# A change to a kernel

A Trainium2 kernel in Tile. Each change is traced through the code before it is run; then its result is given, and at the end why.

## The inputs

From the reference program:

~~~python
D_MODEL = 1024
BATCH = 1
SEQ = 1024
DEPTH = 1
D_MIX = D_MODEL
D_SGU = D_MIX // 2
SGU_GROUPS = 4
SGU_GROUP_DIM = D_SGU // SGU_GROUPS
CHUNK = 128
N_HEADS = 8
HEAD_DIM = (D_MIX - D_SGU) // N_HEADS
N_KV_HEADS = 2
GQA_GROUP = N_HEADS // N_KV_HEADS
ROT_DIM = HEAD_DIM // 4
ROPE_THETA = 500000.0
IDX_HEADS = 8
IDX_DIM = 64
TOPK_MAX = 256
Q_BLOCK = 128
D_FF = 4 * D_MODEL
EPS = 1e-6
COL_SIZES = (D_SGU, D_SGU,
             N_HEADS * HEAD_DIM,
             N_KV_HEADS * HEAD_DIM,
             N_KV_HEADS * HEAD_DIM,
             IDX_HEADS * IDX_DIM,
             IDX_DIM,
             IDX_HEADS)
D_IN = sum(COL_SIZES)
_first_inputs = first_inputs
_narrow_inputs = first_inputs
RWKV_WIDTH = D_MODEL // 2
RWKV_HEAD = 64
RWKV_HEADS = RWKV_WIDTH // RWKV_HEAD
DECAY_LORA = 64
AAA_LORA = 64
GATE_LORA = 128
LNX_EPS = 64e-5
DECAY_SCALE = math.exp(-0.5)
SSM_WIDTH = D_MODEL // 2
SSM_GROUP = 16
SSM_GROUPS = SSM_WIDTH // SSM_GROUP
SSM_STATE = 64
def setup_inputs(seed=0):
    out = dict(first_inputs(seed))
    for name, value in second_inputs(seed + 1).items():
        if name != "x":
            out[name + "_2"] = value
    return out
def setup_inputs(seed=0):
    import zlib
    import numpy as np
    out = dict(_drawn_inputs(seed))
    spreads = {}
    factors = {}
    for name, (base, spread) in spreads.items():
        noise = np.random.default_rng([zlib.crc32(name.encode()), seed]).standard_normal(out[name].shape)
        drawn = base * np.exp(spread * noise) if base else spread * noise
        out[name] = __import__('jax').numpy.asarray(drawn.astype(out[name].dtype))
    for name, factor in factors.items():
        out[name] = (out[name] * factor).astype(out[name].dtype)
    return out
~~~

## The kernel

This version passes the check below. Parts that the changes do not touch are left out, as marked.

~~~python
import math
from contextlib import ExitStack
from itertools import zip_longest
import concourse.bass as bass
import concourse.tile as tile
from concourse import mybir
F32 = mybir.dt.float32
F32R = mybir.dt.float32r
I32 = mybir.dt.int32
F16 = mybir.dt.float16
U8 = mybir.dt.uint8
AF = mybir.ActivationFunctionType
OP = mybir.AluOpType
AX = mybir.AxisListType
PSUM = bass.MemoryType.PSUM
# ... lines 16 to 19 left out
P = 128
# ... lines 21 to 29 left out
class Kernel:
    def __init__(self, ctx, tc, I, out):
        self.ctx, self.tc, self.nc, self.I, self.out = ctx, tc, tc.nc, I, out
# ... lines 33 to 41 left out
    def split(self, hi, lo, src, engine=None):
        with self.urgent():
            self.nc.scalar.copy(hi, src)
# ... lines 45 to 92 left out
    def stage_cols(self, t, name, rows, queue):
        nc = self.nc
        r = 0
        for key, row in rows:
# ... lines 97 to 102 left out
        nc.scalar.copy(c, ps[:, :r])
        r = 0
        for key, row in rows:
# ... lines 106 to 110 left out
        row = self.rowp.tile([P, D], F32, name="row")
# ... lines 112 to 120 left out
    def expand(self, row, cols):
        nc = self.nc
        for a in range(2):
            ps = self.mm.tile([P, 512], F32, name="mm")
            for b in range(4):
                nc.tensor.matmul(ps[:, b * P:(b + 1) * P], cols[:, 4 * a + b:4 * a + b + 1].to_broadcast([P, P]),
                                 self.ident, start=True, stop=True)
            nc.scalar.copy(row[:, a * 512:(a + 1) * 512], ps)
    def token_major(self, w, kt, c0, n, aT, in_turn=False, before=iter(())):
        pss = [self.mm.tile([P, 512], F32, name="mm") for j in range(4)]
        def part(j, k, b):
            t = slice(j * P, (j + 1) * P)
# ... lines 133 to 172 left out
        nc, I = self.nc, self.I
# ... lines 174 to 207 left out
    def norm_T(self, rows, scale, bias=None, psums=("mm", "mm"), early=0, stops=(4,)):
# ... lines 209 to 222 left out
        for kt in range(8):
# ... lines 224 to 235 left out
            with self.urgent():
                if kt % 2 == 0:
                    nc.scalar.activation(f, ps, AF.Identity, scale=scale[:, kt:kt + 1], bias=bias[:, kt:kt + 1])
                    nc.scalar.copy(hi, f)
                    nc.vector.tensor_tensor(lo, f, hi.bitcast(F32), op=OP.subtract)
                else:
                    nc.vector.tensor_scalar(f, ps, scale[:, kt:kt + 1], bias[:, kt:kt + 1], op0=OP.mult, op1=OP.add)
                    nc.scalar.copy(hi, f)
                    nc.gpsimd.tensor_tensor(lo, f, hi.bitcast(F32), op=OP.subtract)
        yield ts
    def scaled_rows(self, tiles, src=None, rstd=None, out=None, scalar=False):
# ... lines 247 to 265 left out
                    c = self.rowp.tile([P, D], F32, name="row")
# ... lines 267 to 278 left out
        nc, I = self.nc, self.I
# ... lines 280 to 285 left out
        I = self.I
# ... lines 287 to 290 left out
        I = self.I
# ... lines 292 to 300 left out
    def rope_setup(self, tmp):
        nc, I = self.nc, self.I
# ... lines 303 to 305 left out
        pf = tmp.tile([8, P], F32, name="posf")
        nc.vector.tensor_copy(pf, pi)
        ps = self.tp.tile([P, 512], F32, name="tp")
        nc.tensor.transpose(ps[:, :8], pf, self.ident[:8, :8])
        posc = tmp.tile([P, 8], F32, name="posc")
        nc.scalar.copy(posc, ps[:, :8])
# ... lines 312 to 360 left out
        for j, name, add in ((2, "G1", 0.0), (3, None, 0.0), (4, "s2", 1.0), (5, "G2", 0.0)):
# ... lines 362 to 364 left out
    def mod_cols(self, name, m, add, c=slice(0, 8)):
# ... lines 366 to 368 left out
    def gain_part(self, k0, k1, ps):
        for _ in self.ada_part(1, k0, k1, ps):
            pass
        c = slice(k0, k1)
        self.mod_cols("s1", self.col["ada"][:, 8:16][:, c], 1.0, c)
    def sgu_setup(self, pool):
        nc, I = self.nc, self.I
# ... lines 376 to 383 left out
        nc.vector.tensor_tensor(v[:, 1], v[:, 0], lower[:, None, :].to_broadcast([P, 4, P]), op=OP.mult)
# ... lines 385 to 387 left out
        nc.scalar.copy(self.wsT.rearrange("p g s -> p (g s)"), ps)
        self.gv = pool.tile([P, 512], F32, name="gv")
        self.bcast_rows(self.gv, I["g_sgu_v"][0], 512)
    def proj(self, h, xn, name, before=iter(())):
# ... lines 392 to 396 left out
    def proj_out(self, h, name, pss):
# ... lines 398 to 410 left out
        for j in range(4):
# ... lines 412 to 414 left out
            if name == "q":
                nc.scalar.copy(qk[:, :512], ps)
                self.rope(tt, qk, 0, 8)
            elif name == "kvq":
                nc.scalar.copy(qk[:, 0:128], ps[:, 0:128])
                nc.scalar.copy(qk[:, 128:384], ps[:, 256:512])
                nc.scalar.copy(qk[:, 384:512], ps[:, 128:256])
                nc.sync.dma_start(self.v_d[tt], qk[:, 384:512])
                self.rope(tt, qk, 512, 6)
            else:
                nc.scalar.copy(qk[:, :320], ps[:, :320])
                nc.scalar.activation(self.wi[:, tt, :], ps[:, 320:328], AF.Copy, scale=8 ** -0.5)
                self.rope(tt, qk, 896, 5)
    def rope(self, tt, qk, c0, nh):
# ... lines 429 to 431 left out
        c = self.cos[:, tt, None].to_broadcast([P, nh, 2, 8])
        t = self.ropep.tile([P, 8, 2, 8], F32, name="rope")[:, :nh]
        for a in range(2):
            s = self.sin[:, tt, a, None, :].to_broadcast([P, nh, 8])
# ... lines 436 to 439 left out
    def sgu(self, h, zv, zu):
        nc = self.nc
        groups = [slice(g * P, (g + 1) * P) for g in range(4)]
# ... lines 443 to 465 left out
    def ki_stack(self, tts):
        nc = self.nc
        for tt in tts:
# ... lines 469 to 471 left out
            nc.scalar.copy(hl[:, 0:64], src[:, :64])
            nc.scalar.copy(hl[:, 64:128], src[:, :64])
# ... lines 474 to 478 left out
            nc.scalar.copy(self.kiT[:, :, tt // 4, tt % 4 * P:tt % 4 * P + P],
                           ps[:, :256].rearrange("p (a t) -> p a t", a=2))
    def kv_stack(self, tts):
        nc = self.nc
        for tt in tts:
# ... lines 484 to 489 left out
            nc.scalar.copy(h4[:, :, 0, 0, :], k3)
            nc.scalar.copy(h4[:, :, 0, 1, :], k3)
# ... lines 492 to 499 left out
            nc.scalar.copy(vhl[:, :, 0:64], v3)
            nc.gpsimd.tensor_tensor(vhl[:, :, 64:128], v3, vhl[:, :, 0:64].bitcast(F32), op=OP.subtract)
    def q_parts(self, tt, c0):
# ... lines 503 to 506 left out
        for a in range(2):
# ... lines 508 to 510 left out
            nc.scalar.copy(h4[:, :, 0, :], s3)
# ... lines 512 to 522 left out
    def index_score(self, tt):
# ... lines 524 to 527 left out
        if tt >= 2:
            q = self.q_stack(self.q_parts(tt, 640))
            for b in range((n + 511) // 512):
                w = min(512, n - b * 512)
                s = slice(b * 512, b * 512 + w)
# ... lines 533 to 554 left out
        V = self.nc.vector
# ... lines 556 to 564 left out
        V.tensor_scalar(t, cnt, 256.0, 1.0, op0=OP.is_ge, op1=OP.subtract)
# ... lines 566 to 574 left out
        before = count(thr, OP.is_gt)[0]
# ... lines 576 to 605 left out
    def attend_scores(self, tt, hp, q):
# ... lines 607 to 613 left out
        for h in (2 * hp, 2 * hp + 1):
# ... lines 615 to 617 left out
            for b in range(nb):
                s = slice(b * wk, (b + 1) * wk)
# ... lines 620 to 635 left out
    def attend_out(self, tt, hp, ps_, ybT):
# ... lines 637 to 640 left out
        for s0 in range(0, tt + 1, 2):
# ... lines 642 to 646 left out
            nc.scalar.copy(t[:, 0, :w], ps[:, :w])
# ... lines 648 to 653 left out
        nc.scalar.copy(t[0:64, :256], o[64:128, :])
        for g in range(2):
            s = slice(g * P, (g + 1) * P)
# ... lines 657 to 664 left out
        nc.scalar.copy(self.ssb[tt // 4][:, tt % 4:tt % 4 + 1], ps[:, 0:1])
# ... lines 666 to 669 left out
            t = self.rowp.tile([P, D], F32, name="row")
# ... lines 671 to 682 left out
    def mix_in(self, h, mT, ybT):
# ... lines 684 to 686 left out
        pr = getattr(self, name).tile([P, 512], F32, name=name)
        for j in range(4):
            nc.tensor.matmul(pr[:, j * P:(j + 1) * P], rb[:, j:j + 1].to_broadcast([P, P]), self.ident, start=True,
                             stop=True)
        for k in range(4):
            t = self.hT.tile([P, 2, 512], F32R, name="hT")
            f = self.sm.tile([P, 520], F32, name="sm")[:, :512]
            nc.vector.scalar_tensor_tensor(f, ybT[k], self.gob[:, k:k + 1], pr, op0=OP.mult, op1=OP.mult)
            with self.urgent():
                nc.scalar.copy(t[:, 0], f)
# ... lines 697 to 718 left out
    def residual(self, h, G, os, ss, src, sums=True):
# ... lines 720 to 736 left out
    def ffn(self, hT, w_up, w_down, blocks=range(8), acc=None, gain=None, weave=None, spare=None):
        nc = self.nc
        add = acc is not None
        acc = acc or []
        ss = G = None
        for fb in blocks:
# ... lines 743 to 758 left out
            def down(cb, jj):
                pss = [self.mm.tile([P, 512], F32, name="mm") for j in range(2)]
                for ks in ((0, 1, 2), (3,)):
                    for j in range(2):
                        t = slice((jj + j) * P, (jj + j + 1) * P)
                        for k in ks:
                            self.mm3(pss[j], (fT[k][0][:, t], fT[k][1][:, t]), ws[cb][k], k == 0, k == 3)
                for j in range(2):
# ... lines 767 to 769 left out
                    with self.urgent():
                        if fb == 0 and not add:
                            nc.scalar.copy(d, pss[j])
# ... lines 773 to 822 left out
        nc, I, tc = self.nc, self.I, self.tc
# ... lines 824 to 841 left out
                    rows = [self.rowp.tile([P, D], F32, name="row") for j in range(3)]
# ... lines 843 to 893 left out
                    rows = [self.rowp.tile([P, D], F32, name="row") for j in range(3)]
# ... lines 895 to 950 left out
        after = self.ffn(hT, I["w_ff1"][0], I["w_ff2"][0], gain="G2", weave=self.s5_steps(0))
# ... lines 952 to 971 left out
        after = self.ffn(hA, *w, range(7, 8), os, gain="nf")
# ... lines 973 to 1002 left out
    def in2_out(self, h, f, ps):
        nc = self.nc
        z = self.sm.tile([P, 520], F32, name="sm")
        if f < 14:
            zz = self.sm.tile([P, 520], F32, name="sm")[:, :512]
            nc.vector.tensor_copy(z[:, 0:1], self.carry[:, f:f + 1])
            nc.scalar.copy(z[:, 1:513], ps)
            nc.vector.tensor_copy(self.carry[:, f:f + 1], z[:, 512:513])
            nc.vector.tensor_tensor(zz, z[:, 0:512], ps, op=OP.subtract)
            nc.vector.scalar_tensor_tensor(zz, zz, self.mu[:, f:f + 1], ps, op0=OP.mult, op1=OP.add)
            nc.sync.dma_start(self.z_d[h][f // 4][:, f % 4, :], zz)
        elif f < 18:
            nc.scalar.copy(z[:, :512].rearrange("p (s n) -> p s n", s=8),
                           ps.rearrange("p (n s) -> p s n", s=8))
            nc.sync.dma_start(self.u_d[h][(f - 14) * P:(f - 13) * P], z[:, :512])
        else:
            nc.scalar.activation(z[:, :512], ps, AF.Sigmoid)
            nc.sync.dma_start(self.gate_d[f - 18][h], z[:, :512])
    def rwkv_setup(self):
        nc, I = self.nc, self.I
        c = self.rkc = self.pool("rkc")
        self.stp = self.pool("stp", 2)
        self.lora = c.tile([P, 512], F32, name="lora")
        nc.sync.dma_start(self.lora[0:64], I["w_decay_up_2"][0])
        nc.sync.dma_start(self.lora[64:128], I["w_aaa_up_2"][0])
        self.wgu = c.tile([P, 512], F32, name="wgu")
        nc.sync.dma_start(self.wgu, I["w_gate_up_2"][0])
        self.reset = c.tile([P, P], F32, name="reset")
        nc.vector.memset(self.reset, 1.0)
        nc.vector.memset(self.reset.rearrange("p (c t) -> p c t", t=64)[:, :, 0:1], 0.0)
        self.mask2 = c.tile([P, 2, 64], F32, name="mask2")
        nc.gpsimd.memset(self.mask2, 1.0)
        for ch in range(2):
            q = self.mask2[64 * ch:64 * ch + 64]
            for m in range(2):
                nc.gpsimd.affine_select(q[:, m, :], q[:, m, :], pattern=[[1, 64]],
                                        compare_op=OP.is_gt if m == 0 else OP.is_ge, fill=0.0, base=0,
                                        channel_multiplier=-1)
        self.ind = c.tile([P, 4, 8], F32, name="ind")
        nc.gpsimd.memset(self.ind, 0.0)
        self.blk = c.tile([P, P], F32, name="blk")
        nc.gpsimd.memset(self.blk, 0.0)
        for e in range(2):
            r = slice(64 * e, 64 * e + 64)
            nc.gpsimd.memset(self.blk[r, r], 1.0)
            for kt in range(4):
                nc.gpsimd.memset(self.ind[r, kt, 2 * kt + e:2 * kt + e + 1], 1.0)
        self.eye2 = c.tile([P, 64], F32, name="eye2")
        nc.vector.tensor_copy(self.eye2[0:64], self.ident[0:64, 0:64])
        nc.vector.tensor_copy(self.eye2[64:128], self.ident[64:128, 64:128])
        self.eye32 = c.tile([P, 8, 32], F32, name="eye32")
        nc.gpsimd.memset(self.eye32, 0.0)
        for g in range(4):
            nc.gpsimd.affine_select(self.eye32[32 * g:32 * g + 32], self.eye32[32 * g:32 * g + 32],
                                    pattern=[[-4, 8], [1, 32]], compare_op=OP.not_equal, fill=-1.0, base=-g,
                                    channel_multiplier=0)
        self.state = self.stp.tile([P, 4, 64], F32, name="state")
        nc.vector.memset(self.state, 0.0)
        self.lt_d = [self.dram.tile([32, 32, 32], F32, name=f"lt_d{t}") for t in range(8)]
        self.tt_d = [self.dram.tile([32, 8, 4, 32], F32, name=f"tt_d{t}") for t in range(8)]
    def rwkv_pools(self, st):
        self.rk = self.pool("rk", st=st)
        self.ew = self.pool("ew", 4, st=st)
        self.TT = self.rk.tile([P, 8, P], F32, name="TT")
        self.nc.vector.memset(self.TT, 0.0)
        self.TI = self.rk.tile([P, 8, 32], F32, name="TI")
        self.nc.vector.memset(self.TI, 0.0)
    def rwkv(self, tt):
        nc = self.nc
        rk = self.rk
        h, tok = tt // 4, slice(tt % 4 * P, tt % 4 * P + P)
        C = math.exp(-0.5)
        V = nc.vector
        def big(name):
            return rk.tile([P, 4, P], F32, name=name)
        def ew():
            return self.ew.tile([P, 4, P], F32, name="ew")
        def flat(t):
            return t.rearrange("p k t -> p (k t)")
        def heads(t):
            return flat(t).rearrange("p (h d) -> p h d", h=8)
        def ps512():
            return self.tp.tile([P, 512], F32, name="tp")
        def k4(t):
# ... lines 1087 to 1092 stand in the diff
            nc.sync.dma_start(dst, self.z_d[h][g][:, :, tok])
        for c in range(2):
            nc.sync.dma_start(zv[:, :, 64 - 64 * c:128 - 64 * c],
                              self.z_d[h][2][:, :, tok.start + 64 * c:tok.start + 64 * c + 64])
        nc.scalar.activation(zw[0:64, 0, :], zw[0:64, 0, :], AF.Tanh)
        nc.scalar.activation(zw[:, 1, :], zw[:, 1, :], AF.Sigmoid)
        pw, pa = ps512(), ps512()
        for kt in range(4):
            f = slice(kt * P, kt * P + P)
            nc.tensor.matmul(pw[:, f], self.lora[0:64, f], zw[0:64, 0, :], start=True, stop=True)
            nc.tensor.matmul(pa[:, f], self.lora[64:128, f], zw[64:128, 0, :], start=True, stop=True)
        sg, a = big("sg"), big("a")
        for kt in range(4):
            f = slice(kt * P, kt * P + P)
            nc.scalar.activation(sg[:, kt, :], pw[:, f], AF.Sigmoid, bias=self.w0[:, kt:kt + 1])
        for kt in range(4):
            f = slice(kt * P, kt * P + P)
            nc.scalar.activation(a[:, kt, :], pa[:, f], AF.Sigmoid, bias=self.a0[:, kt:kt + 1])
        A, Ai = big("A"), big("Ai")
        for kt in range(4):
            V.tensor_tensor_scan(A[:, kt, :], self.reset, sg[:, kt, :], 0.0, op0=OP.mult, op1=OP.add)
        V.tensor_tensor(sg, A, sg, op=OP.subtract)
        nc.scalar.activation(sg, sg, AF.Exp, scale=-C)
        nc.scalar.activation(Ai, A, AF.Exp, scale=C)
        nc.scalar.activation(A, A, AF.Exp, scale=-C)
        Ae = rk.tile([P, 4, 2], F32, name="Ae")
        V.tensor_copy(Ae, A.rearrange("p k (c t) -> p k c t", c=2)[:, :, :, 63])
        kk, sq = big("kk"), ew()
        V.tensor_tensor(kk, zk, bc(self.k_k), op=OP.mult)
        nc.scalar.activation(sq, kk, AF.Square)
        pss = ps512()
        for kt in range(4):
            nc.tensor.matmul(pss[:, :8], sq[:, kt, :], self.ind[:, kt, :], start=(kt == 0), stop=(kt == 3))
        inv = rk.tile([P, 8], F32, name="inv")
        V.tensor_scalar(inv, pss[:, :8], 1e-24, None, op0=OP.max)
        nc.gpsimd.tensor_tensor(inv, inv, self.mhalf[:, :8], op=OP.pow)
        pi = ps512()
        for i in range(8):
            nc.tensor.matmul(pi[64 * (i % 2):64 * (i % 2) + 64, i // 2 * P:i // 2 * P + P],
                             inv[:, i:i + 1].to_broadcast([P, 64]), self.ident, start=True, stop=True)
        V.tensor_tensor(kk, kk, k4(pi), op=OP.mult)
        PR = rk.tile([P, 2, 4, P], F32, name="PR")
        V.tensor_tensor(PR[:, 0], kk, sg, op=OP.mult)
        V.tensor_tensor(kk, kk, a, op=OP.mult)
        BK = rk.tile([P, 4, 4, 64], F32, name="BK")
        def c2(t):
            return t.rearrange("p k (c t) -> p k c t", c=2)
        V.tensor_tensor(BK[:, :, 0::3], c2(kk), c2(Ai), op=OP.mult)
        V.scalar_tensor_tensor(a, a, -1.0, bc(self.k_a), op0=OP.add, op1=OP.mult)
        V.scalar_tensor_tensor(a, a, 1.0, zk, op0=OP.add, op1=OP.mult)
        V.tensor_tensor(BK[:, :, 1:3], c2(a), c2(Ai), op=OP.mult)
        V.tensor_tensor(PR[:, 1], zr, A, op=OP.mult)
        MM = rk.tile([P, 8, 2, 2, 64], F32, name="MM")
        for hh in range(0, 8, 2):
            for e in range(2):
                r = slice(64 * e, 64 * e + 64)
                ps = ps512()[:, :256].rearrange("p (c a i) -> p c a i", c=2, a=2)
                for c in range(2):
                    nc.tensor.matmul(ps[:, c], BK[r, hh // 2, 2 * c:2 * c + 2, :].rearrange("p x t -> p (x t)"),
                                     PR[r, :, hh // 2, 64 * c:64 * c + 64], start=True, stop=True)
                V.tensor_tensor(MM[:, hh + e], ps, self.mask2[:, None].to_broadcast([P, 2, 2, 64]), op=OP.mult)
        lt = rk.tile([P, 8, 32], F32, name="ltc")
        for b in range(4):
            r = slice(32 * b, 32 * b + 32)
            V.tensor_copy(lt[r], MM[r, :, b // 2, 0, 32 * (b % 2):32 * (b % 2) + 32])
        for b in range(4):
            nc.sync.dma_start(self.lt_d[tt][8 * b:8 * b + 8].rearrange("h j i -> j h i"), lt[32 * b:32 * b + 32])
        L = rk.tile([P, 32, 32], F32, name="L")
        nc.sync.dma_start(L, self.lt_d[tt].rearrange("b j i -> b (j i)")[None].to_broadcast([4, 32, 1024]))
        PQ = rk.tile([P, 8, 2, 64], F32, name="PQ")
        XV = rk.tile([P, 2, 8, 64], F32, name="XV")
        TBK = rk.tile([P, 2, 512], F32, name="TBK")
        ps = ps512()
        for kt in range(4):
            self.transpose(ps[:, kt * P:kt * P + P], PR[:, 0, kt, :])
        V.tensor_copy(PQ[:, :, 0, :], ps.rearrange("p (h d) -> p h d", h=8))
        ps = ps512()
        for kt in range(4):
            self.transpose(ps[:, kt * P:kt * P + P], zv[:, kt, :])
        for c in range(2):
            r = slice(64 - 64 * c, 128 - 64 * c)
            nc.scalar.copy(XV[r, c], ps[r].rearrange("p (h d) -> p h d", h=8))
        for c in range(2):
            ps = ps512()
            for kt in range(4):
                self.transpose(ps[:, kt * P:kt * P + P],
# ... lines 1179 to 1187 stand in the diff
        pg, pb = ps512(), ps512()
        G1, W = big("G1"), big("W")
        for kt in range(4):
            f = slice(kt * P, kt * P + P)
            nc.tensor.matmul(pg[:, f], self.wgu[:, f], zw[:, 1, :], start=True, stop=True)
        V.tensor_tensor(zr, zr, bc(self.r_k), op=OP.mult)
        V.tensor_tensor(zr, zr, a, op=OP.mult)
        nc.tensor.matmul(pb, self.blk, flat(zr), start=True, stop=True)
        for c in range(2):
            V.tensor_tensor(c2(W)[:, :, c], c2(k4(pb))[:, :, c], c2(zv)[:, :, 1 - c], op=OP.mult)
        V.tensor_tensor(W, W, bc(self.lnb), op=OP.add)
        V.tensor_tensor(W, W, k4(pg), op=OP.mult)
        V.tensor_tensor(G1, k4(pg), bc(self.lnw), op=OP.mult)
        T = rk.tile([P, 8, 32], F32, name="T")
        tmp = rk.tile([P, 8, 32], F32, name="Ttmp")
        nc.gpsimd.tensor_copy(T, self.eye32)
        for j in range(31):
            n = j // 4 + 1
            w = 31 - j
            V.tensor_tensor(tmp[:, :n, :w], L[:, j:j + 1, j + 1:].to_broadcast([P, n, w]),
                            T[:, :n, j:j + 1].to_broadcast([P, n, w]), op=OP.mult)
            V.tensor_tensor(T[:, :n, j + 1:], T[:, :n, j + 1:], tmp[:, :n, :w], op=OP.subtract)
        for cg in range(4):
            nc.sync.dma_start(self.tt_d[tt][:, :, cg, :], T[32 * cg:32 * cg + 32])
        TT, TI = self.TT, self.TI
        for c in range(2):
            nc.gpsimd.memset(TT[64 * c:64 * c + 32, :, 64 * c + 32:64 * c + 64], 0.0)
        for r in range(4):
            nc.sync.dma_start(TT[32 * r:32 * r + 32, :, 32 * r:32 * r + 32],
                              self.tt_d[tt][8 * r:8 * r + 8].rearrange("h m g i -> (m g) h i"))
        for c in range(2):
# ... lines 1219 to 1236 stand in the diff
        X = rk.tile([P, 8, 64], F32, name="X")
        for hg in range(2):
            hs = slice(4 * hg, 4 * hg + 4)
            px = ps512()
            for hh in range(4):
                nc.tensor.matmul(px[:, hh * P:hh * P + P], TT[:, 4 * hg + hh, :],
                                 PQ[:, 4 * hg + hh].rearrange("p a d -> p (a d)"), start=True, stop=True)
            px = px.rearrange("p (h a d) -> p h a d", h=4, a=2)
            V.tensor_copy(X[:, hs], px[:, :, 0, :])
            for c in range(2):
# ... lines 1247 to 1279 stand in the diff
            for i in range(8):
                r = slice(64 * (i % 2), 64 * (i % 2) + 64)
                nc.tensor.matmul(pst[r, i // 2 * 64:i // 2 * 64 + 64], FT[r, i // 2, q], self.state[r, i // 2, :],
                                 start=True, stop=True)
            new = self.stp.tile([P, 4, 64], F32, name="state")
            V.tensor_tensor(new, pst[:, :256].rearrange("p (k d) -> p k d", k=4), HC[:, :, q], op=OP.add)
            V.tensor_tensor(new, new, Ae[:, :, c:c + 1].to_broadcast([P, 4, 64]), op=OP.mult)
            self.state = new
        yt, y2t = ew(), ew()
        y, y2 = heads(yt), heads(y2t)
        mu = rk.tile([P, 8], F32, name="mu8")
        py = [t[:, :256].rearrange("p (h d) -> p h d", h=4) for t in py]
        for e in range(2):
            V.tensor_reduce(mu[:, e::2], py[e], axis=AX.X, op=OP.add)
        V.tensor_scalar(mu, mu, 1.0 / 64, None, op0=OP.mult)
        for e in range(2):
            V.tensor_tensor(y[:, e::2, :], py[e], mu[:, e::2, None].to_broadcast([P, 4, 64]), op=OP.subtract)
        nc.scalar.activation(y2, y, AF.Square)
        var = rk.tile([P, 8], F32, name="var8")
        V.tensor_reduce(var, y2, axis=AX.X, op=OP.add)
        r = self.rstd(var, 8, 1.0 / 64, 64e-5, rk)
        V.tensor_tensor(y, y, r[:, :, None].to_broadcast([P, 8, 64]), op=OP.mult)
        po = ps512()
        for kt in range(4):
            self.transpose(po[:, kt * P:kt * P + P], yt[:, kt, :])
        V.tensor_tensor(G1, k4(po), G1, op=OP.mult)
        V.tensor_tensor(G1, G1, W, op=OP.add)
        nc.sync.dma_start(self.y_d[h][:, :, tok], G1)
    def s5_setup_steps(self):
        with ExitStack() as st:
            yield from self.s5_setup(st)
    def s5_setup(self, st):
        nc, I, tc = self.nc, self.I, self.tc
        V, G = nc.vector, nc.gpsimd
        d = self.dram
        self.in_d = d.tile([P, 16, 2, P], F32, name="in_d")
        self.toep_d = d.tile([P, 32, P], F32, name="toep_d")
        self.out_d = d.tile([P, 32, P], F32, name="out_d")
        self.rot_d = d.tile([P, 2, 16, 64], F32, name="rot_d")
        p = st.enter_context(tc.tile_pool(name="s5c", bufs=1))
        w = st.enter_context(tc.tile_pool(name="s5w", bufs=2))
        rows = p.tile([16, 2, P], F32, name="rows")
        ldt = p.tile([16, 2], F32, name="ldt")
        for x, n in ((0, "a_re_2"), (1, "a_im_2")):
            nc.sync.dma_start(rows[:, x], I[n][0].rearrange("(q e) s -> q (e s)", e=2))
        nc.sync.dma_start(ldt, I["log_dt_2"][0].rearrange("(q e) -> q e", e=2))
        rdt = p.tile([16, 2, 64], F32, name="rows_dt")
        V.tensor_copy(rdt, ldt[:, :, None].to_broadcast([16, 2, 64]))
        src = self.sm.tile([P, 520], F32, name="sm")[:, :512].rearrange("p (x a e s) -> p x a e s", x=2, a=2, e=2)
        for x, n in ((0, "c_re_2"), (1, "c_im_2")):
            for a in range(2):
                v = I[n][0][16 * a:16 * a + 16].rearrange("(q e) c s -> e q c s", e=2)
                for e in range(2):
                    nc.sync.dma_start(src[:, x, a, e, :], v[e])
        yield
        ps = self.mm.tile([P, 512], F32, name="mm")
        for i, r in enumerate((rows[:, 0], rows[:, 1], rdt.rearrange("q e s -> q (e s)"))):
            nc.tensor.transpose(ps[:, 16 * i:16 * i + 16], r, self.ident[:16, :16])
        cols = p.tile([P, 3, 16], F32, name="cols")
        nc.scalar.copy(cols.rearrange("p i q -> p (i q)"), ps[:, :48])
        are, aim, dt = (cols[:, i] for i in range(3))
        ps = self.mm.tile([P, 512], F32, name="mm")
        for i in range(4):
            self.transpose(ps[:, i * P:i * P + P], src[:, i // 2, i % 2].rearrange("p e s -> p (e s)"))
        ct = p.tile([P, 2, 16, 16], F32, name="ct")
        nc.scalar.copy(ct.rearrange("p x q c -> p (x q c)"), ps)
        nc.scalar.activation(dt, dt, AF.Exp)
        V.tensor_scalar(are, are, -1e-4, None, op0=OP.min)
        t0, t1, mag, ang, co, si = (p.tile([P, 16], F32, name=n) for n in ("t0", "t1", "mag", "ang", "co", "si"))
        V.tensor_tensor(t0, dt, are, op=OP.mult)
        nc.scalar.activation(mag, t0, AF.Exp)
        V.tensor_tensor(ang, dt, aim, op=OP.mult)
        self.sincos(si, ang, 0.0, p, "s5s")
        self.sincos(co, ang, 0.25, p, "s5c")
        pw = p.tile([P, 2, 9, 16], F32, name="pw")
        V.memset(pw[:, 0, 0, :], 1.0)
        V.memset(pw[:, 1, 0, :], 0.0)
        V.tensor_tensor(pw[:, 0, 1, :], mag, co, op=OP.mult)
        V.tensor_tensor(pw[:, 1, 1, :], mag, si, op=OP.mult)
        for l in range(2, 9):
# ... lines 1360 to 1367 left out
        V.tensor_tensor(t0, mag, mag, op=OP.mult)
        V.tensor_tensor(t0, t0, t0, op=OP.mult)
        V.tensor_tensor(self.rho, t0, t0, op=OP.mult)
        V.tensor_scalar(ang, ang, 8.0, None, op0=OP.mult)
# ... lines 1372 to 1376 left out
        for l in range(6):
            k = 1 << l
            a, b = w.tile([P, 16, 32], F32, name="cma")[:, :, :k], w.tile([P, 16, 32], F32, name="cmb")[:, :, :k]
            er, ei = (rot[x][:, :, k - 1:k].to_broadcast([P, 16, k]) for x in range(2))
# ... lines 1381 to 1390 left out
        V.tensor_tensor(t0, are, are, op=OP.mult)
        V.tensor_tensor(t1, aim, aim, op=OP.mult)
        V.tensor_tensor(den, t0, t1, op=OP.add)
        V.reciprocal(den, den)
        V.tensor_scalar(nr, pw[:, 0, 1, :], -1.0, None, op0=OP.add)
        V.tensor_tensor(t0, nr, are, op=OP.mult)
        V.tensor_tensor(t1, pw[:, 1, 1, :], aim, op=OP.mult)
        V.tensor_tensor(cr, t0, t1, op=OP.add)
        V.tensor_tensor(cr, cr, den, op=OP.mult)
        V.tensor_tensor(t0, pw[:, 1, 1, :], are, op=OP.mult)
        V.tensor_tensor(t1, nr, aim, op=OP.mult)
        V.tensor_tensor(ci, t0, t1, op=OP.subtract)
        V.tensor_tensor(ci, ci, den, op=OP.mult)
        def cmul(xr, xi, br, bi, or_, oi, neg_i=False):
            shape = [P, 16, 16]
            xr = xr[:, :, None].to_broadcast(shape)
            xi = xi[:, :, None].to_broadcast(shape)
# ... lines 1408 to 1430 left out
        for e in range(2):
            r = slice(64 * e, 64 * e + 64)
# ... lines 1433 to 1450 left out
        for s in range(8):
# ... lines 1452 to 1454 left out
            for a in range(4):
                nc.scalar.copy(big[a][:, :, s * 16:s * 16 + 16],
# ... lines 1457 to 1460 left out
        for a in range(4):
            IN = self.hT.tile([P, 8, P], F32, name="hT")
            for i in range(2):
# ... lines 1464 to 1466 left out
                nc.scalar.copy(IN[:, 4 * i:4 * i + 4, :], ps.rearrange("p (b s) -> p b s", b=4))
# ... lines 1468 to 1474 left out
    def s5_pools(self, st):
# ... lines 1476 to 1483 left out
        nc.vector.tensor_copy(self.decay[:, :, 1:], self.rho[:, :, None].to_broadcast([P, 16, 64]))
# ... lines 1485 to 1493 left out
    def s5(self, h):
        nc = self.nc
        V = nc.vector
        X = self.xs5
        if h:
            V.tensor_copy(X[:, :, :, 0], self.s5last)
        else:
            V.memset(X[:, :, :, 0], 0.0)
# ... lines 1502 to 1505 left out
        for kt in range(4):
            IN = self.s5_w(self.in_d[:, 4 * kt:4 * kt + 4].rearrange("p q x s -> p (q x) s"))
            ps = self.tp.tile([P, 512], F32, name="tp").rearrange("p (x q n) -> p x q n", x=2, q=4)
            for q in range(4):
                for x in range(2):
                    for e in range(2):
                        r = slice(64 * e, 64 * e + 64)
                        nc.tensor.matmul(ps[r, x, q, :], IN[:, 2 * q + x, r], u[:, 8 * kt + 2 * q + e, :], start=True,
                                         stop=True)
            for x in range(2):
                nc.scalar.copy(X[:, x, 4 * kt:4 * kt + 4, 1:65], ps[:, x])
        co, si = self.rot[:, 0], self.rot[:, 1]
        t0, t1 = self.s5t[:, 0], self.s5t[:, 1]
        xr, xi = X[:, 0, :, 1:], X[:, 1, :, 1:]
# ... lines 1520 to 1527 left out
        for x in range(2):
            f = X[:, x].rearrange("p q n -> p (q n)")
            V.tensor_tensor_scan(f, self.decay.rearrange("p q n -> p (q n)"), f, 0.0, op0=OP.mult, op1=OP.add)
        rotate(OP.subtract, OP.add)
        if h == 0:
            self.s5last = self.consts.tile([P, 2, 16], F32, name="s5last")
            V.tensor_copy(self.s5last, X[:, :, :, 64])
        Xs = self.s5t.rearrange("p a q n -> p (a q) n")
        for e in range(2):
            for x in range(2):
                src, dst = X[64 * e:64 * e + 64, x, :, 0:64], Xs[64 * x:64 * x + 64, e::2, :]
                if e == x:
                    nc.gpsimd.tensor_copy(dst, src)
                else:
                    nc.scalar.copy(dst, src)
# ... lines 1543 to 1561 left out
    def merge_in(self, h):
        nc = self.nc
        y5, yr = [], []
        with ExitStack() as st:
            yin = self.pool("yin", 4, st=st)
            for k in range(4):
# ... lines 1568 to 1572 left out
                nc.scalar.copy(t4[:, 0], fp)
# ... lines 1574 to 1582 left out
    def merge(self, h, y5, yr):
        nc, I = self.nc, self.I
        sb = []
        for db in range(4):
            wa = self.load_w(I["w_glu_2"][0], 0, 4, db * 256, 256)
            wb = self.load_w(I["w_glu_2"][0], 0, 4, D + db * 256, 256)
            for m in range(2):
                d = db * 2 + m
                ms = slice(m * P, m * P + P)
# ... lines 1592 to 1606 left out
        for db in range(4):
            wp = self.load_w(I["w_rwkv_proj_2"][0], 0, 4, db * 256, 256)
            for m in range(2):
                d = db * 2 + m
                ms = slice(m * P, m * P + P)
# ... lines 1612 to 1642 left out
    I = {k: nc.dram_tensor(k, v.shape, mybir.dt.from_np(v.dtype), kind="ExternalInput").ap() for k, v in arrays.items()}
# ... lines 1644 to 1648 left out
~~~

## The check

Each version is built for the chip and then run in the instruction-level simulator with its race detector on. The run must end, and the outputs must be finite and agree with the reference within bounds. A version can fail by a data race, a semaphore race, a deadlock, NaN or inf, wrong values, a read of memory that it has not written, or a refusal by the build. The simulator fills memory that was never written with NaN and refuses most reads of bytes that still belong to an earlier tile. Tile gives a tile its slot at its first write; tiles of one tag take their slots in the order in which the code first writes them, while other ready work may be reordered; a deadlock over slots is found when the kernel is built. The race detector takes semaphore waits and drains, with what follows from them, as order. Queue order serves between TensorE's matmuls and transposes, except in the row-tile case below; on another engine it does not order a compute instruction's write after an earlier compute instruction's read, whatever the distance. It also counts as data races, when nothing orders them, two engines on one PSUM bank and 32-partition quadrant, reads included; two matmuls from different row tiles of one tiling mode into one bank and quadrant; and two Pool instructions in which different Q7 cores both read or both write the same 16 partitions, the cores being counted from each operand's start partition. A wait on an engine's compute instruction covers its earlier compute instructions. Most reads of SBUF or PSUM bytes last written under another tensor's name are refused, padding included.

## Change 1, to the kernel above

~~~diff
--- before.py
+++ after.py
@@ -1087,6 +1087,9 @@
             return t.rearrange("p (k t) -> p k t", k=4)
         def bc(col):
             return col[:, :, None].to_broadcast([P, 4, P])
+        def pair(i):
+            return slice(64 * (i % 2), 64 * (i % 2) + 64), slice(i // 2 * 64, i // 2 * 64 + 64)
+        chunks = [(c, slice(64 * c, 64 * c + 64)) for c in range(2)]
         zr, zk, zv = big("zr"), big("zk"), big("zv")
         zw = rk.tile([P, 2, P], F32, name="zw")
         for g, dst in ((3, zw), (1, zk), (0, zr)):
@@ -1179,9 +1182,9 @@
                                BK[:, kt, 2 * c:2 * c + 2, :].rearrange("p x t -> p (x t)"))
             nc.scalar.copy(TBK[:, c], ps)
         pq = ps512()
-        for c in range(2):
-            r = slice(64 - 64 * c, 128 - 64 * c)
-            for i in range(8):
+        for i in range(8):
+            for c in range(2):
+                r = slice(64 - 64 * c, 128 - 64 * c)
                 nc.tensor.matmul(pq[64 * c:64 * c + 64, i * 64:i * 64 + 64], MM[r, i, c, 0, :], XV[r, c, i, :],
                                  start=True, stop=True)
         nc.scalar.copy(PQ[:, :, 1, :], pq.rearrange("p (h d) -> p h d", h=8))
@@ -1219,18 +1222,16 @@
             r = slice(64 * c, 64 * c + 32)
             V.transpose(TI[r], TT[r, :, 64 * c:64 * c + 32])
         pz = ps512()
-        for c in range(2):
-            q = slice(64 * c, 64 * c + 64)
-            for i in range(8):
+        for i in range(8):
+            for c, q in chunks:
                 nc.tensor.matmul(pz[q, i * 32:i * 32 + 32], MM[q, i, c, 0, :], TI[q, i, :], start=True, stop=True)
         Z = rk.tile([P, 8, 32], F32, name="Z")
         nc.scalar.copy(Z, pz[:, :256].rearrange("p (h j) -> p h j", h=8))
         po = ps512()
-        for c in range(2):
-            q, r = slice(64 * c, 64 * c + 64), slice(64 * c, 64 * c + 32)
-            for i in range(8):
-                nc.tensor.matmul(po[r, i * 32:i * 32 + 32], Z[q, i, :], TT[q, i, 64 * c + 32:64 * c + 64], start=True,
-                                 stop=True)
+        for i in range(8):
+            for c, q in chunks:
+                nc.tensor.matmul(po[64 * c:64 * c + 32, i * 32:i * 32 + 32], Z[q, i, :], TT[q, i, 64 * c + 32:64 * c + 64],
+                                 start=True, stop=True)
         for c in range(2):
             r = slice(64 * c, 64 * c + 32)
             nc.scalar.copy(TT[r, :, 64 * c + 32:64 * c + 64], po[r, :256].rearrange("p (h i) -> p h i", h=8))
@@ -1247,33 +1248,38 @@
                 q = slice(64 * c, 64 * c + 64)
                 nc.scalar.copy(XV[q, c, hs], px[q, :, 1, :])
         RT, FT, HC = ew(), ew(), ew()
-        for c in range(2):
-            q = slice(64 * c, 64 * c + 64)
-            pr = ps512()[:, :256]
+        pr = [ps512(), ps512()]
+        for i in range(8):
+            r, o = pair(i)
+            for c, q in chunks:
+                nc.tensor.matmul(pr[c][r, o], X[q, i, :], MM[q, i, c, 1, :], start=True, stop=True)
+        for c, q in chunks:
+            V.tensor_tensor(RT[:, :, q], pr[c][:, :256].rearrange("p (k t) -> p k t", k=4), PR[:, 1, :, q], op=OP.add)
+        pf = [ps512(), ps512()]
+        for i in range(8):
+            r, o = pair(i)
+            for c, q in chunks:
+                nc.tensor.matmul(pf[c][r, o], X[q, i, :], TBK[q, c, i * 64:i * 64 + 64], start=True, stop=True)
+        for c, q in chunks:
+            V.tensor_tensor(FT[:, :, q], pf[c][:, :256].rearrange("p (k d) -> p k d", d=64),
+                            self.eye2[:, None, :].to_broadcast([P, 4, 64]), op=OP.add)
+        ph = ps512().rearrange("p (c x) -> p c x", c=2)
+        for c, q in chunks:
             for i in range(8):
-                r = slice(64 * (i % 2), 64 * (i % 2) + 64)
-                nc.tensor.matmul(pr[r, i // 2 * 64:i // 2 * 64 + 64], X[q, i, :], MM[q, i, c, 1, :], start=True,
-                                 stop=True)
-            V.tensor_tensor(RT[:, :, q], pr.rearrange("p (k t) -> p k t", k=4), PR[:, 1, :, q], op=OP.add)
-        for c in range(2):
-            q = slice(64 * c, 64 * c + 64)
-            pf, ph = ps512(), ps512()
+                r, o = pair(i)
+                nc.tensor.matmul(ph[r, c, o], TBK[:, c, i * 64:i * 64 + 64], XV[:, c, i, :], start=True, stop=True)
+        for c, q in chunks:
+            nc.scalar.copy(HC[:, :, q], ph[:, c].rearrange("p (k d) -> p k d", d=64))
+        py = [ps512(), ps512()]
+        for i in range(8):
+            for c, q in chunks:
+                nc.tensor.matmul(py[i % 2][q, pair(i)[1]], MM[:, i, c, 1, :], XV[:, c, i, :], start=(i < 2), stop=False,
+                                 skip_group_check=True)
+        for c, q in chunks:
             for i in range(8):
-                r, hc = slice(64 * (i % 2), 64 * (i % 2) + 64), slice(i * 64, i * 64 + 64)
-                o = slice(i // 2 * 64, i // 2 * 64 + 64)
-                nc.tensor.matmul(pf[r, o], X[q, i, :], TBK[q, c, hc], start=True, stop=True)
-                nc.tensor.matmul(ph[r, o], TBK[:, c, hc], XV[:, c, i, :], start=True, stop=True)
-            V.tensor_tensor(FT[:, :, q], pf[:, :256].rearrange("p (k d) -> p k d", d=64),
-                            self.eye2[:, None, :].to_broadcast([P, 4, 64]), op=OP.add)
-            nc.scalar.copy(HC[:, :, q], ph[:, :256].rearrange("p (k d) -> p k d", d=64))
-        py = [ps512(), ps512()]
-        for c in range(2):
-            q = slice(64 * c, 64 * c + 64)
-            for i in range(8):
-                r = slice(64 * (i % 2), 64 * (i % 2) + 64)
-                o = py[i % 2][q, i // 2 * 64:i // 2 * 64 + 64]
-                nc.tensor.matmul(o, MM[:, i, c, 1, :], XV[:, c, i, :], start=True, stop=False)
-                nc.tensor.matmul(o, RT[r, i // 2, q], self.state[r, i // 2, :], start=False, stop=True)
+                r, o = pair(i)
+                nc.tensor.matmul(py[i % 2][q, o], RT[r, i // 2, q], self.state[r, i // 2, :], start=False, stop=True,
+                                 skip_group_check=True)
             if tt == 7 and c == 1:
                 break
             pst = ps512()
~~~

### Trace

1. The hunks, in order.
- Hunk 1 adds `pair(i)` (partitions `64*(i%2)` onward, columns `i//2*64` onward) and `chunks`; no instruction.
- Hunk 2 swaps the loops of the `pq` matmuls: `i` outer, `c` inner; one tile of tag "tp".
- Hunk 3 makes the same swap for `pz` and `po`.
- Hunk 4a: `pr` becomes a list of two "tp" tiles, written interleaved, then read into `RT`.
- Hunk 4b: `pf` becomes a list of two tiles, read into `FT`; `ph` becomes one tile viewed `[P, 2, 256]`, read into `HC`.
- Hunk 4c: the 16 first `py` matmuls are issued together with `start=(i < 2)`; the state matmuls follow per chunk with `start=False`; both carry `skip_group_check=True`.

2. `pair`. i=0 gives partitions 0:64, columns 0:64; i=5 gives 64:128, 128:192; i=7 gives 64:128, 192:256. These equal the removed inline slices.

3. `pq`. Do two row tiles now meet in one bank and quadrant? For c=0, `r` is 64:128, so the operands sit in row tile 64 and the output is `pq[0:64, i*64:...]`, quadrants 0 and 1. For c=1, `r` is 0:64, row tile 0, output `pq[64:128]`, quadrants 2 and 3. Each quadrant is written from a single row tile. Every matmul is `start=True, stop=True`; the Trainium skill, "PSUM — Partial Sum Buffer", states that such a start clears bits, not data, so earlier columns survive. All 512 columns are written on all partitions before the copy into `PQ`.

4. `pz` and `po`. `pz[q, i*32:...]` takes operands on `q` and writes partitions `q`: c=0 row tile 0 into quadrants 0-1, c=1 row tile 64 into quadrants 2-3. `po[64*c:64*c+32]` is the old `r` spelled out: quadrant 0 from row tile 0, quadrant 2 from row tile 64. The copy loop after it sets its own `r`. The two row tiles never share a quadrant here.

5. `pr`. `pr[c][r, o]` has operands on `q`, so `pr[0]` is written only from row tile 0 and `pr[1]` only from row tile 64. They are two live tiles, hence two banks. i=0..7 fill partitions 0:128, columns 0:256 of each, exactly what `pr[c][:, :256]` reads as `[P, 4, 64]`, matching `RT[:, :, q]`. One PSUM input on VectorE, as allowed.

6. `pf`. Same layout: `X[q, i, :]` and `TBK[q, c, i*64:i*64+64]`, where the slice equals the old `hc`; one row tile per tile. A freed `pr` bank can be reused by a `pf` tile of the other row tile; that first write waits on the release, which follows the VectorE read of `pr`, itself waiting on the matmuls. Semaphores carry that order.

7. `ph`. The view is `[P, 2, 256]`; `ph[r, c, o]` for c=0 covers columns 0:256, for c=1 columns 256:512, e.g. c=1, i=7: partitions 64:128, columns 448:512. Operands span 128 partitions, one row tile. `XV[:, c, i, :]` is complete: half from the `zv` transposes, half from `XV[q, c, hs]`. Both copies into `HC` are on ScalarE and come after all 16 matmuls in the code; no later matmul writes this tile, so no TensorE write overlaps a ScalarE read of the bank once the copy waits on its bank's writers. Even a narrower dependency is not in play, since Tile serialises two engines on one bank of a tensor.

8. Slots of "tp". The size of the pool is in lines left out. A lower bound follows from the passing code: `py[0]`, `py[1]` stay live until the reductions, while `pst` is written for c=0, so at least 3 slots. In the new code `pr[0]` and `pr[1]` take at most 2 at once; `pf` likewise 2. The releases depend on VectorE reads that need only `PR`, `eye2` and the `ew` tiles `RT`, `FT`. `ph` needs 1, then `py` 2 plus `pst`. First-write order is pr0, pr1, pf0, pf1, ph, py0, py1, pst, and apart from py0 and py1, whose c=1 adds need the state from `pst`, no release waits on a later tile. The peak stays 3. For "ew" (4 slots) the first writes remain RT, FT, HC, then `yt`, `y2t`; no cycle forms.

9. `py`, first pass, written-bits by hand. Bank `py[0]` takes even i.
- i=0, c=0: start, clears quadrants 0-1, writes columns 0:64, bits set there.
- i=0, c=1: start, clears quadrants 2-3 only; quadrants 0-1 keep their bits.
- i=1: the same two starts in bank `py[1]`.
- i=2, c=0: no start, columns 64:128 of quadrants 0-1, bits clear, so it overwrites and sets.
- i=6, c=1: columns 192:256 of quadrants 2-3, overwrite; i=7 does so in `py[1]`.
Each bank and quadrant pair gets exactly one start, on the first matmul issued there, with later groups on disjoint columns. The same skill page names this as a working idiom. The Trainium skill, "TensorE: Matmul & The Clock Gate", states that matmuls start and end in program order; the scheduler could reorder ready work only where no dependency binds it, and the writes to each bank go to one tile. The output is 64 partitions (`MM[:, i, c, 1, :]` has 64 columns), so whole quadrants are written and no idle partition holds a stale bit.

10. `py`, second pass. c=0, i=0: `py[0][0:64, 0:64]`, bit set, adds `RT[0:64, 0, 0:64]` against `state[0:64, 0]`. i=1: `py[1][0:64, 0:64]`, operands on 64:128. c=1, i=7: `py[1][64:128, 192:256]`. No start is issued into these banks between the passes; `pst` is another live tile, another bank. Each element receives one overwrite and one add, the sum the old pair of matmuls gave.

11. Row tiles in the second pass. `py[0]` gets only even i, row tile 0; `py[1]` only odd i, row tile 64. The first pass uses all 128 rows, another tiling mode, which the stated rule does not pair with these. `pst[r, ...]` has operands on `r` and output on `r`, separate quadrants.

12. State order. The c=0 matmuls read `self.state` before `self.state = new`; the c=1 matmuls are traced after it and read the updated tile. The hoisted first pass reads no state. The break at `tt == 7, c == 1` still comes after the c=1 adds. The reductions over `py[e]` follow all matmuls in the code, and columns 0:256 are fully written. No engine other than TensorE touches `py` earlier.

13. `skip_group_check=True` is a new keyword; the Trainium skill does not say what it does, and no printed line shows it refused. Nothing fails on it from the code as printed.

14. Weighing. No fault was followed to a failure. The riskiest new access is the non-start overwrite and later accumulation in `py`, closed by `start=(i < 2)` with `c` as the inner loop, which gives one clearing start per bank and quadrant pair. Residual risks are the unseen pool size, the keyword, and scheduling order among the `py` writes. The version is expected to pass.

Verdict before the run: it passes the check (chance of passing: 85 in 100).

### Result

The version passed the check. It also gave the right result on a Trainium2 chip.

## Why change 1 passed

A near version failed with a data race:

~~~text
PsumBankConflict: PSUM bank conflict (core 0): PE WRITE(tp_11325) and the earlier PE WRITE(tp_11325) both use PSUM bank 5, partitions 0-31, and nothing orders them: the earlier instruction is PE instruction #5101 and engine PE is only synchronized with PE instructions through #5089. PSUM collision: two Tensor Engine matmuls from different row tiles (stationary operands at SBUF partitions 0 and 64, tiling mode 64x64) write the same PSUM bank quadrant (partitions 0-63 and 0-63) without ordering. The PE array runs different row tiles of one tiling mode concurrently; on trn2 this is NRT error 1004 (PSUM_COLLISION) at 4 or more fp32 columns per matmul and silently wrong sums at 1-2 columns.
[cut]
~~~

From that version to this one (the hunks that bear on the fault; 4 others are left out):

~~~diff
--- before.py
+++ after.py
@@ -1248,21 +1249,18 @@
                 nc.scalar.copy(XV[q, c, hs], px[q, :, 1, :])
         RT, FT, HC = ew(), ew(), ew()
-        def pair(i):
-            return slice(64 * (i % 2), 64 * (i % 2) + 64), slice(i // 2 * 64, i // 2 * 64 + 64)
-        chunks = [(c, slice(64 * c, 64 * c + 64)) for c in range(2)]
-        pr = ps512().rearrange("p (c x) -> p c x", c=2)
+        pr = [ps512(), ps512()]
+        for i in range(8):
+            r, o = pair(i)
+            for c, q in chunks:
+                nc.tensor.matmul(pr[c][r, o], X[q, i, :], MM[q, i, c, 1, :], start=True, stop=True)
         for c, q in chunks:
-            for i in range(8):
-                r, o = pair(i)
-                nc.tensor.matmul(pr[r, c, o], X[q, i, :], MM[q, i, c, 1, :], start=True, stop=True)
+            V.tensor_tensor(RT[:, :, q], pr[c][:, :256].rearrange("p (k t) -> p k t", k=4), PR[:, 1, :, q], op=OP.add)
+        pf = [ps512(), ps512()]
+        for i in range(8):
+            r, o = pair(i)
+            for c, q in chunks:
+                nc.tensor.matmul(pf[c][r, o], X[q, i, :], TBK[q, c, i * 64:i * 64 + 64], start=True, stop=True)
         for c, q in chunks:
-            V.tensor_tensor(RT[:, :, q], pr[:, c].rearrange("p (k t) -> p k t", k=4), PR[:, 1, :, q], op=OP.add)
-        pf = ps512().rearrange("p (c x) -> p c x", c=2)
-        for c, q in chunks:
-            for i in range(8):
-                r, o = pair(i)
-                nc.tensor.matmul(pf[r, c, o], X[q, i, :], TBK[q, c, i * 64:i * 64 + 64], start=True, stop=True)
-        for c, q in chunks:
-            V.tensor_tensor(FT[:, :, q], pf[:, c].rearrange("p (k d) -> p k d", d=64),
+            V.tensor_tensor(FT[:, :, q], pf[c][:, :256].rearrange("p (k d) -> p k d", d=64),
                             self.eye2[:, None, :].to_broadcast([P, 4, 64]), op=OP.add)
         ph = ps512().rearrange("p (c x) -> p c x", c=2)
~~~

The weakest place is the PSUM layout of `pr` and `pf`. Their matmuls take `X[q, i, :]` as the stationary operand, so chunk 0 runs in the row tile at partition 0 and chunk 1 in the one at partition 64. The output partitions come from `pair(i)` and ignore `c`: i=0 writes partitions 0:64 for both chunks.

The rule is in the message and in the Trainium skill, "PSUM — Partial Sum Buffer": matmuls from different row tiles of one tiling mode must not write one bank and quadrant without ordering, even on disjoint columns; the two agree. `pr = [ps512(), ps512()]` and `pf = [ps512(), ps512()]` give each chunk its own live tile, hence its own bank.

The near version used `ps512().rearrange("p (c x) -> p c x", c=2)`: chunk 0 in columns 0:256, chunk 1 in 256:512 of one bank. Its message shows two writes to `tp_11325`, bank 5, stationary operands at partitions 0 and 64, both outputs on 0-63. The pair is likely `pr`, written first; `pf` has the same fault.

`ph` keeps the shared view and stays right because `TBK[:, c, ...]` and `XV[:, c, i, :]` span all 128 partitions. `pq`, `pz` and `po` send each chunk to its own quadrants. The original kernel was protected by a fresh `ps512()` per chunk.

The trace in hindsight. Step 5 decided it, with step 6 for `pf`: one row tile per tile, two tiles, two banks. Step 9's count of one start per bank and quadrant, which `start=(i < 2)` gives, holds, but step 14 ranked `py` as the riskiest access, while the near version's message points at the `pr`/`pf` layout.

The result settles the three open doubts: the "tp" pool had enough slots, `skip_group_check=True` builds, and the `py` accumulation gave right values, on the chip run too. Step 8 had only a lower bound for the left-out pool size, step 13 on an undocumented keyword, and step 9's claim that the `py` writes keep their order was a guess about the scheduler.

To carry over. When merging or interleaving 64-row matmuls into fewer PSUM tiles, list for each matmul the operand's start partition and the output's bank and quadrant; two row tiles of one tiling mode that write the same quadrant need separate tiles, or a wait or an explicit drain between them, and disjoint columns do not help.
